# A change to a kernel

A Trainium2 kernel in Tile for eight cores. Each change is traced through the code before it is run; then its result is given, and at the end why.

## The inputs

From the reference program:

~~~python
D_MODEL = 1024
BATCH = 1
SEQ = 1024
DEPTH = 1
GM_WIDTH = D_MODEL
GM_GROUPS = 8
GM_GROUP_DIM = GM_WIDTH // GM_GROUPS
GM_CHUNK = 128
SSM_D_INNER = 2 * D_MODEL
SSM_HEAD_DIM = 64
SSM_HEADS = SSM_D_INNER // SSM_HEAD_DIM
SSM_GROUPS = 8
SSM_HEADS_PER_GROUP = SSM_HEADS // SSM_GROUPS
SSM_STATE = 128
SSM_CONV = 4
SSM_CHUNK = 128
SSM_CONV_DIM = SSM_D_INNER + 2 * SSM_GROUPS * SSM_STATE
N_BRANCH = 2
SPLITS = (
    GM_WIDTH,
    2 * GM_WIDTH,
    3 * GM_WIDTH,
    3 * GM_WIDTH + SSM_D_INNER,
    3 * GM_WIDTH + SSM_D_INNER + SSM_CONV_DIM,
    3 * GM_WIDTH + SSM_D_INNER + SSM_CONV_DIM + SSM_HEADS,
    3 * GM_WIDTH + SSM_D_INNER + SSM_CONV_DIM + SSM_HEADS + D_MODEL,
)
N_IN = 3 * GM_WIDTH + SSM_D_INNER + SSM_CONV_DIM + SSM_HEADS + N_BRANCH * D_MODEL
EPS = 1e-6
kernel_name = "hybrid_gmlp_ssd_gated_merge"
_drawn_inputs = setup_float32
def setup_float32(seed: int = 0) -> dict:
    key = jax.random.key(0)
    ks = jax.random.split(key, 24)
    nrm = jax.random.normal
    L, D = DEPTH, D_MODEL
    dt0 = jnp.exp(jax.random.uniform(ks[10], (L, SSM_HEADS), minval=np.log(1e-3), maxval=np.log(1e-1)))
    return {
        "x": nrm(ks[0], (BATCH, SEQ, D), jnp.float32),
        "c": nrm(ks[1], (BATCH, D), jnp.float32),
        "ada_w": nrm(ks[2], (L, D, 3 * D), jnp.float32) * D ** -0.5,
        "ada_b": 0.01 * nrm(ks[3], (L, 3 * D), jnp.float32),
        "norm_w": 1.0 + 0.1 * nrm(ks[4], (L, D), jnp.float32),
        "w_in": nrm(ks[5], (L, D, N_IN), jnp.float32) * D ** -0.5,
        "gm_ln_w": 1.0 + 0.1 * nrm(ks[6], (L, GM_WIDTH), jnp.float32),
        "gm_ln_b": 0.01 * nrm(ks[7], (L, GM_WIDTH), jnp.float32),
        "gm_ws": nrm(ks[8], (L, GM_GROUPS, GM_CHUNK, GM_CHUNK), jnp.float32) * GM_CHUNK ** -0.5,
        "gm_bs": 1.0 + 0.1 * nrm(ks[9], (L, GM_GROUPS, GM_CHUNK), jnp.float32),
        "conv_w": nrm(ks[11], (L, SSM_CONV, SSM_CONV_DIM), jnp.float32) * SSM_CONV ** -0.5,
        "conv_b": 0.01 * nrm(ks[12], (L, SSM_CONV_DIM), jnp.float32),
        "dt_bias": dt0 + jnp.log(-jnp.expm1(-dt0)),
        "a_log": jnp.log(jax.random.uniform(ks[13], (L, SSM_HEADS), minval=1.0, maxval=16.0)),
        "d_skip": 1.0 + 0.1 * nrm(ks[14], (L, SSM_HEADS), jnp.float32),
        "ssm_norm_w": 1.0 + 0.1 * nrm(ks[15], (L, SSM_D_INNER), jnp.float32),
        "w_proj_a": nrm(ks[16], (L, GM_WIDTH, D), jnp.float32) * GM_WIDTH ** -0.5,
        "w_proj_b": nrm(ks[17], (L, SSM_D_INNER, D), jnp.float32) * SSM_D_INNER ** -0.5,
        "w_out": nrm(ks[18], (L, D, D), jnp.float32) * D ** -0.5,
        "final_norm_w": 1.0 + 0.1 * nrm(ks[19], (D,), jnp.float32),
    }
def setup_float32(seed=0):
    import zlib
    import numpy as np
    out = dict(_drawn_inputs(seed))
    spreads = {}
    factors = {'ada_b': 5.493,
     'gm_ln_w': 3.422,
     'gm_ln_b': 39.527,
     'conv_b': 24.003,
     'd_skip': 20.294,
     'gm_bs': 2.72}
    for name, (base, spread) in spreads.items():
        noise = np.random.default_rng([zlib.crc32(name.encode()), seed]).standard_normal(out[name].shape)
        drawn = base * np.exp(spread * noise) if base else spread * noise
        out[name] = __import__('jax').numpy.asarray(drawn.astype(out[name].dtype))
    for name, factor in factors.items():
        out[name] = (out[name] * factor).astype(out[name].dtype)
    return out
def setup_inputs():
    return {k: jnp.asarray(v).astype(jnp.bfloat16) for k, v in setup_float32(0).items()}
~~~

## The kernel

This version passes the check below.

~~~python
import concourse.bass as bass
import concourse.tile as tile
from concourse import mybir
from concourse.masks import make_identity
A = mybir.AluOpType
F = mybir.ActivationFunctionType
bf = mybir.dt.bfloat16
f32 = mybir.dt.float32
GRP = [list(range(8))]
R8 = ("core_a", "core_b", "hbm")
EPS = 1e-6
def input_shard_spec():
    return {
        "gm_ln_w": (None, R8),
        "gm_ln_b": (None, R8),
        "gm_ws": (None, R8, None, None),
        "gm_bs": (None, R8, None),
        "dt_bias": (None, R8),
        "a_log": (None, R8),
        "d_skip": (None, R8),
        "ssm_norm_w": (None, R8),
    }
def kernel(tc, ins, outs):
    nc = tc.nc
    V, S, T, P = nc.vector, nc.scalar, nc.tensor, nc.gpsimd
    nc_allow = nc.allow_low_precision("bf16 operands, fp32 accumulation") if hasattr(nc, "allow_low_precision") else None
    x = ins["x"][0]
    w_in = ins["w_in"][0]
    out = outs[0][0]
    SY = nc.sync
    ACTE = mybir.EngineType.Activation
    def after(late, early, why):
        tc.add_manual_dep(late.ins, early.ins.name, mybir.DependencyInfo(mybir.DependencyClass.Sync, mybir.DependencyReason.DATA), reason=why)
    with tc.sbuf_pool(name="sb", bufs=1) as sb, tc.sbuf_pool(name="wk", bufs=2) as wk, tc.psum_pool(name="mmp", bufs=3) as mmp:
        warm = sb.tile([128, 512], bf, name="warm")
        V.memset(warm[:], 0.0)
        cn = sb.tile([16, 128], bf, name="cn")
        S.dma_start(out=cn[0:8, :], in_=ins["c"][0].rearrange("(k p) -> k p", p=128))
        S.dma_start(out=cn[8:16, :], in_=ins["norm_w"][0].rearrange("(k p) -> k p", p=128))
        xt = sb.tile([128, 8, 1024], bf, name="xt", tag="big1")
        for j in range(2):
            SY.dma_start(out=xt[:, j, :], in_=x[j * 128:(j + 1) * 128, :])
        pid = SY.partition_id()
        w_v = w_in.rearrange("(k p) c -> p k c", p=128)
        ada_v = ins["ada_w"][0].rearrange("(k p) n -> p k n", p=128)
        ada = sb.tile([128, 8, 384], bf, name="ada", tag="ada")
        adab = sb.tile([1, 384], bf, name="adab")
        SY.dma_start(out=ada[:, :, 0:256], in_=ada_v[:, :, bass.ds(pid * 256, 256)])
        SY.dma_start(out=adab[:, 0:256], in_=ins["ada_b"][:, bass.ds(pid * 256, 256)])
        for j in range(2, 4):
            SY.dma_start(out=xt[:, j, :], in_=x[j * 128:(j + 1) * 128, :])
        def wload(tile_ap, base, mul):
            return SY.dma_start(out=tile_ap, in_=w_v[:, :, bass.ds(pid * mul + base, tile_ap.shape[-1])])
        w_xbc = sb.tile([128, 8, 512], bf, name="w_xbc", tag="wx")
        w_tok = sb.tile([128, 8, 388], bf, name="w_tok")
        w_cm = sb.tile([128, 4, 8, 128], bf, name="w_cm")
        wload(w_xbc[:, :, 384:512], 8192, 128)
        ident = sb.tile([128, 128], bf, name="ident")
        make_identity(nc, ident[:])
        id8 = sb.tile([8, 8], f32, name="id8")
        make_identity(nc, id8[:])
        mhalf = sb.tile([128, 8], f32, name="mhalf")
        P.memset(mhalf[:], -0.5)
        xbc = sb.tile([128, 4, 3 + 1024], bf, name="xbc", tag="xbc")
        P.memset(xbc[:, :, 0:3], 0.0)
        hT = sb.tile([128, 8, 1024], bf, name="hT", tag="big2")
        cvo = sb.tile([128, 4, 1024], bf, name="cvo")
        szt = sb.tile([128, 8, 256], bf, name="szt")
        vg = sb.tile([128, 8, 128], bf, name="vg")
        gu = sb.tile([128, 1024], bf, name="gu")
        ug = sb.tile([128, 1024], bf, name="ug")
        S1 = sb.tile([128, 8, 3, 128], bf, name="S1")
        S2 = sb.tile([128, 8, 2, 128], bf, name="S2")
        def rsqrt(dst, src, scale, bias, n):
            tmp = wk.tile([128, 8], f32, name="rsq")
            V.tensor_scalar(tmp[:, 0:n], src, scale, bias, A.mult, A.add)
            P.tensor_tensor(dst, tmp[:, 0:n], mhalf[:, 0:n], A.pow)
        def gather(dst, src, pat):
            with tc.collective(replica_groups=GRP, shared_outs=[dst], sems=1) as cc:
                inc = cc.remote_dma_broadcast_einops(dst, src, remote_sem=cc.sems[0], repeat=pat)
                cc.wait_inc(cc.sems[0], inc, acquire=[dst])
        with tc.manual_schedule(engines={ACTE}):
            with tc.psum_pool(name="pa", bufs=1) as pa:
                mps = pa.tile([128, 512], f32, name="mps")
                for _ in range(10):
                    T.matmul(mps[:], lhsT=warm[:, 0:128], rhs=warm[:], start=True, stop=True)
                cnp = mmp.tile([128, 1024], bf, name="mm")
                T.transpose(cnp[:, 0:16], cn[:], ident[0:16, 0:16])
                cs = sb.tile([128, 8], bf, name="cs")
                S.activation(cs[:], cnp[:, 0:8], F.Silu)
                normw = sb.tile([128, 8], f32, name="normw")
                V.tensor_copy(normw[:], cnp[:, 8:16])
                mps = pa.tile([128, 512], f32, name="mps")
                for k in range(8):
                    T.matmul(mps[0:1, 0:256], lhsT=cs[:, k:k + 1], rhs=ada[:, k, 0:256], start=(k == 0), stop=(k == 7))
                mrow = sb.tile([1, 256], f32, name="mrow")
                mr = V.tensor_tensor(mrow[:], mps[0:1, 0:256], adab[:, 0:256], A.add)
                mall = sb.tile([8, 256], f32, name="mall")
                gather(mall[:], mrow[:], "R p f -> S (R p) f")
                ld = wload(w_xbc[:, :, 0:256], 5120, 256)
                after(ld, mr, "modulation row goes out first")
                wload(w_xbc[:, :, 256:384], 7168, 128)
                for j in range(4, 8):
                    SY.dma_start(out=xt[:, j, :], in_=x[j * 128:(j + 1) * 128, :])
                for j in range(2):
                    T.transpose(mps[:, j:16:2], mall[:, j * 128:(j + 1) * 128], id8[:])
                amul = sb.tile([128, 8], f32, name="amul")
                shf = sb.tile([128, 8], f32, name="shf")
                V.scalar_tensor_tensor(amul[:], mps[:, 8:16], 1.0, normw[:], A.add, A.mult)
                V.tensor_copy(shf[:], mps[:, 0:8])
                ss = sb.tile([128, 8, 2], f32, name="ss")
                sst = sb.tile([128, 8], f32, name="sst")
                rst = sb.tile([128, 8], f32, name="rst")
                xps = {}
                def xstats(h):
                    xps[h] = [pa.tile([128, 2, 512], bf, name=f"xps{q}") for q in range(4)]
                    for jj in range(4):
                        j = h * 4 + jj
                        junk = wk.tile([128, 1024], bf, name="junk")
                        S.activation(junk[:, 0:512], xt[:, j, 0:512], F.Square, accum_out=ss[:, j, 0:1])
                        V.scalar_tensor_tensor(junk[:, 512:1024], xt[:, j, 512:1024], 1.0, xt[:, j, 512:1024], A.mult, A.mult, accum_out=ss[:, j, 1:2])
                        V.tensor_tensor(sst[:, j:j + 1], ss[:, j, 0:1], ss[:, j, 1:2], A.add)
                        rsqrt(rst[:, j:j + 1], sst[:, j:j + 1], 1.0 / 1024, EPS, 1)
                        xs_ = wk.tile([128, 1024], bf, name="xsn")
                        V.tensor_scalar(xs_[:], xt[:, j, :], rst[:, j:j + 1], None, A.mult)
                        for k in range(8):
                            T.transpose(xps[h][k // 2][:, k % 2, jj * 128:(jj + 1) * 128], xs_[:, k * 128:(k + 1) * 128], ident[:])
                def xevac(h):
                    for k in range(8):
                        o = hT[:, k, h * 512:(h + 1) * 512]
                        if k % 2 == 0:
                            V.tensor_scalar(o, xps[h][k // 2][:, k % 2, :], amul[:, k:k + 1], shf[:, k:k + 1], A.mult, A.add)
                        else:
                            S.activation(o, xps[h][k // 2][:, k % 2, :], F.Identity, scale=amul[:, k:k + 1], bias=shf[:, k:k + 1])
                xstats(0)
                xevac(0)
                xstats(1)
                xevac(1)
            dtb = sb.tile([128, 3, 4], bf, name="dtb")
            for i, n in enumerate(("dt_bias", "a_log", "d_skip")):
                SY.dma_start(out=dtb[:, i, :], in_=ins[n][:].to_broadcast([128, 4]))
            cwb = sb.tile([128, 4, 5], bf, name="cwb")
            cw_v = ins["conv_w"][0].rearrange("t c -> c t")
            cb_v = ins["conv_b"][:].rearrange("o c -> c o")
            for i, (base, mul) in enumerate(((0, 256), (128, 256), (2048, 128), (3072, 128))):
                SY.dma_start(out=cwb[:, i, 0:4], in_=cw_v[bass.ds(pid * mul + base, 128), :])
                SY.dma_start(out=cwb[:, i, 4:5], in_=cb_v[bass.ds(pid * mul + base, 128), :])
            wload(w_tok[:, :, 384:388], 9216, 4)
            wload(w_tok[:, :, 256:384], 1024, 128)
            wload(w_cm[:, 0], 0, 128)
            wload(w_tok[:, :, 0:256], 3072, 256)
            wload(w_cm[:, 1], 2048, 128)
            wload(w_cm[:, 2], 9248, 128)
            wload(w_cm[:, 3], 10272, 128)
            SY.dma_start(out=ada[:, :, 256:384], in_=ada_v[:, :, bass.ds(pid * 128 + 2048, 128)])
            SY.dma_start(out=adab[:, 256:384], in_=ins["ada_b"][:, bass.ds(pid * 128 + 2048, 128)])
            gws = sb.tile([128, 128], bf, name="gws")
            SY.dma_start(out=gws[:], in_=ins["gm_ws"][0, 0])
            gbs = sb.tile([1, 128], bf, name="gbs")
            SY.dma_start(out=gbs[:], in_=ins["gm_bs"][0])
            lnwb = sb.tile([128, 2, 128], bf, name="lnwb")
            SY.dma_start(out=lnwb[:, 0, :], in_=ins["gm_ln_w"][:].to_broadcast([128, 128]))
            SY.dma_start(out=lnwb[:, 1, :], in_=ins["gm_ln_b"][:].to_broadcast([128, 128]))
            snw = sb.tile([128, 2], bf, name="snw")
            SY.dma_start(out=snw[:], in_=ins["ssm_norm_w"][0].rearrange("(i p) -> p i", p=128))
            wpa = sb.tile([128, 8, 1024], bf, name="wpa")
            wpb = sb.tile([128, 16, 1024], bf, name="wpb")
            wo = sb.tile([128, 8, 1024], bf, name="wo", tag="big1")
            for dst, src, n in ((wpa, "w_proj_a", 4), (wpb, "w_proj_b", 8), (wo, "w_out", 4)):
                v = ins[src][0].rearrange("(k p) c -> p k c", p=128)
                for i in range(n):
                    SY.dma_start(out=dst[:, i * 2:(i + 1) * 2, :], in_=v[:, i * 2:(i + 1) * 2, :])
            xown = sb.tile([128, 1024], bf, name="xown")
            SY.dma_start(out=xown[:], in_=x[bass.ds(pid * 128, 128), :])
            fnw = sb.tile([128, 1024], bf, name="fnw")
            SY.dma_start(out=fnw[:], in_=ins["final_norm_w"][:].unsqueeze(0).to_broadcast([128, 1024]))
            ones = sb.tile([128, 128], bf, name="ones")
            P.memset(ones[:], 1.0)
            U = sb.tile([128, 128], bf, name="U")
            P.affine_select(out=U[:], in_=ones[:], pattern=[[1, 128]], compare_op=A.is_ge, fill=0.0, base=0, channel_multiplier=-1)
            L = sb.tile([128, 128], bf, name="L")
            P.affine_select(out=L[:], in_=ones[:], pattern=[[-1, 128]], compare_op=A.is_gt, fill=0.0, base=0, channel_multiplier=1)
            cwf = sb.tile([128, 4, 5], f32, name="cwf")
            P.tensor_copy(cwf[:], cwb[:])
            snf = sb.tile([128, 2], f32, name="snf")
            P.tensor_copy(snf[:], snw[:])
            dskc = sb.tile([128, 2], f32, name="dskc")
            P.tensor_copy(dskc[0:64, :], dtb[0:64, 2, 0:4:2])
            P.tensor_copy(dskc[64:128, :], dtb[64:128, 2, 1:4:2])
            dgd = sb.tile([128, 2, 128], bf, name="dgd")
            for i in range(2):
                P.tensor_scalar(dgd[:, i, :], ident[:], dskc[:, i:i + 1], None, A.mult)
            pb = tc.psum_pool(name="pb", bufs=1)
            pbc = pb
            pb = pbc.__enter__()
            def proj_cm(w_ap, h, ps):
                for k in range(8):
                    T.matmul(ps[:], lhsT=w_ap(k), rhs=hT[:, k, h * 512:(h + 1) * 512], start=(k == 0), stop=(k == 7))
            def conv(i, h, eng):
                o = h * 512
                sfx = "p" if eng is P else ""
                acc = wk.tile([128, 512], bf, name="cacc" + sfx)
                eng.tensor_scalar(acc[:], xbc[:, i, o:o + 512], cwf[:, i, 0:1], cwf[:, i, 4:5], A.mult, A.add)
                for t in range(1, 4):
                    tm = wk.tile([128, 512], bf, name="ctmp" + sfx)
                    eng.tensor_scalar(tm[:], xbc[:, i, o + t:o + t + 512], cwf[:, i, t:t + 1], 0.0, A.mult, A.add)
                    a2 = wk.tile([128, 512], bf, name="cacc" + sfx)
                    eng.tensor_tensor(a2[:], acc[:], tm[:], A.add)
                    acc = a2
                return acc
            dtr = pb.tile([128, 8, 4], f32, name="cbp")
            for h in range(2):
                accs = []
                for i in (3, 2, 0, 1):
                    ps = mmp.tile([128, 512], f32, name="mm")
                    proj_cm(lambda k: w_xbc[:, k, i * 128:(i + 1) * 128], h, ps)
                    S.activation(xbc[:, i, 3 + h * 512:3 + (h + 1) * 512], ps[:], F.Identity)
                    accs.append((i, conv(i, h, P if i == 3 else V)))
                for i, acc in accs[1:] + accs[:1]:
                    S.activation(cvo[:, i, h * 512:(h + 1) * 512], acc[:], F.Silu)
                for c in range(h * 4, h * 4 + 4):
                    for k in range(8):
                        T.matmul(dtr[:, c, :], lhsT=hT[:, k, c * 128:(c + 1) * 128], rhs=w_tok[:, k, 384:388], start=(k == 0), stop=(k == 7))
            dt = sb.tile([128, 8, 4], f32, name="dt")
            V.tensor_tensor(dt[:], dtr[:], dtb[:, 0, :].unsqueeze(1).to_broadcast([128, 8, 4]), A.add)
            S.activation(dt[:], dt[:], F.Softplus)
            bst = sb.tile([128, 8, 6], f32, name="bst")
            for h in range(2):
                ps = mmp.tile([128, 4, 128], f32, name="mm")
                for q in range(4):
                    c = h * 4 + q
                    for k in range(8):
                        T.matmul(ps[:, q, :], lhsT=hT[:, k, c * 128:(c + 1) * 128], rhs=w_tok[:, k, 256:384], start=(k == 0), stop=(k == 7))
                S.activation(vg[:, h * 4:(h + 1) * 4, :], ps[:], F.Gelu_apprx_tanh)
                for c in range(h * 4, h * 4 + 4):
                    V.bn_stats(bst[:, c, :], vg[:, c, :])
            for h in range(2):
                psu = mmp.tile([128, 512], f32, name="mm")
                proj_cm(lambda k: w_cm[:, 0, k, :], h, psu)
                S.activation(gu[:, h * 512:(h + 1) * 512], psu[:], F.Gelu_apprx_tanh)
        bsa = sb.tile([128, 8, 48], f32, name="bsa")
        gather(bsa[:], bst[:].rearrange("p a b -> p (a b)"), "R p f -> S p R f")
        aneg = sb.tile([128, 4], f32, name="aneg")
        S.activation(aneg[:], dtb[:, 1, :], F.Exp)
        adt = sb.tile([128, 8, 4], f32, name="adt")
        V.scalar_tensor_tensor(adt[:], dt[:], -1.0, aneg[:].unsqueeze(1).to_broadcast([128, 8, 4]), A.mult, A.mult)
        ahi = sb.tile([128, 8, 4], bf, name="ahi")
        V.tensor_copy(ahi[:], adt[:])
        alo = sb.tile([128, 8, 4], bf, name="alo")
        V.tensor_tensor(alo[:], adt[:], ahi[:], A.subtract)
        cum = pb.tile([128, 3, 32], f32, name="csp")
        for q, m in enumerate((U, L, ones)):
            T.matmul(cum[:, q, :], lhsT=m[:], rhs=ahi[:].rearrange("p a b -> p (a b)"), start=True, stop=False)
            T.matmul(cum[:, q, :], lhsT=m[:], rhs=alo[:].rearrange("p a b -> p (a b)"), start=False, stop=True)
        ecum = sb.tile([128, 3, 8, 4], f32, name="ecum")
        S.activation(ecum[:].rearrange("p q a b -> p q (a b)"), cum[:], F.Exp)
        st32 = sb.tile([128, 256], f32, name="st32")
        stb = None
        r4 = lambda ap: ap.rearrange("p (r q) -> p r q", r=4)
        for c in range(8):
            tk = slice(c * 128, (c + 1) * 128)
            psz = mmp.tile([128, 512], f32, name="mm")
            for k in range(8):
                T.matmul(psz[:, 0:256], lhsT=hT[:, k, tk], rhs=w_tok[:, k, 0:256], start=(k == 0), stop=(k == 7))
            thz = wk.tile([128, 256], bf, name="thz")
            S.activation(thz[:], psz[:, 0:256], F.Tanh, scale=0.5)
            V.scalar_tensor_tensor(szt[:, c, :], thz[:], 1.0, psz[:, 0:256], A.add, A.mult)
            La = wk.tile([128, 4, 128], bf, name="La")
            P.tensor_tensor(La[:], L[:].unsqueeze(1).to_broadcast([128, 4, 128]), ahi[:, c, :].unsqueeze(2).to_broadcast([128, 4, 128]), A.mult)
            tp = pb.tile([128, 1024], bf, name="tp")
            for i in range(3):
                T.transpose(tp[:, i * 128:(i + 1) * 128], cvo[:, i, tk], ident[:])
            xd = wk.tile([128, 4, 64], bf, name="xd")
            V.tensor_tensor(xd[:], r4(tp[:, 0:256]), dt[:, c, :].unsqueeze(2).to_broadcast([128, 4, 64]), A.mult)
            btk = wk.tile([128, 128], bf, name="btk")
            S.copy(btk[:], tp[:, 256:384])
            xdd = wk.tile([128, 4, 64], bf, name="xdd")
            V.tensor_tensor(xdd[:], xd[:], ecum[:, 1, c, :].unsqueeze(2).to_broadcast([128, 4, 64]), A.mult)
            dif = pb.tile([128, 4, 128], f32, name="dif")
            for r in range(4):
                T.matmul(dif[:, r, :], lhsT=La[:, r, :], rhs=U[:], start=True, stop=True)
            E = wk.tile([128, 4, 128], bf, name="E")
            S.activation(E[:], dif[:], F.Exp)
            cbp = pb.tile([128, 128], f32, name="cbp")
            T.matmul(cbp[:], lhsT=cvo[:, 2, tk], rhs=cvo[:, 3, tk], start=True, stop=True)
            cbm = wk.tile([128, 128], bf, name="cbm")
            V.tensor_tensor(cbm[:], cbp[:], U[:], A.mult)
            M = wk.tile([128, 4, 128], bf, name="M")
            V.tensor_tensor(M[:], E[:], cbm[:].unsqueeze(1).to_broadcast([128, 4, 128]), A.mult)
            if c < 7:
                csp = pb.tile([128, 256], f32, name="csp")
                T.matmul(csp[:], lhsT=btk[:], rhs=xdd[:].rearrange("p r q -> p (r q)"), start=True, stop=True)
            yp = pb.tile([128, 512], f32, name="yp")
            for i in range(2):
                T.matmul(yp[:, i * 128:(i + 1) * 128], lhsT=cvo[:, i, tk], rhs=dgd[:, i, :], start=(i == 0), stop=False, skip_group_check=True)
            for r in range(4):
                T.matmul(yp[:, r * 64:(r + 1) * 64], lhsT=M[:, r, :], rhs=xd[:, r, :], start=False, stop=(r == 3 and c == 0), skip_group_check=True)
            if c > 0:
                T.matmul(yp[:, 256:512], lhsT=cvo[:, 3, tk], rhs=stb[:], start=False, stop=True, skip_group_check=True)
            if c < 7:
                if c == 0:
                    V.tensor_copy(st32[:], csp[:])
                else:
                    P.tensor_tensor(r4(st32[:]), r4(st32[:]), ecum[:, 2, c, :].unsqueeze(2).to_broadcast([128, 4, 64]), A.mult)
                    V.tensor_tensor(st32[:], st32[:], csp[:], A.add)
                stb = wk.tile([128, 256], bf, name="stb")
                P.tensor_copy(stb[:], st32[:])
            yz = wk.tile([128, 256], bf, name="yz")
            if c > 0:
                t1 = wk.tile([128, 256], f32, name="t1")
                V.tensor_tensor(r4(t1[:]), r4(yp[:, 256:512]), ecum[:, 0, c, :].unsqueeze(2).to_broadcast([128, 4, 64]), A.mult)
                t2 = wk.tile([128, 256], bf, name="t2")
                V.tensor_tensor(t2[:], t1[:], yp[:, 0:256], A.add)
                V.tensor_tensor(yz[:], t2[:], szt[:, c, :], A.mult)
            else:
                V.tensor_tensor(yz[:], yp[:, 0:256], szt[:, c, :], A.mult)
            junk2 = wk.tile([128, 256], bf, name="junk2", tag="junk")
            sy = wk.tile([128, 1], f32, name="sy")
            S.activation(junk2[:], yz[:], F.Square, scale=0.5, accum_out=sy[:])
            ry = wk.tile([128, 1], f32, name="ry")
            rsqrt(ry[:], sy[:], 1.0 / 256, EPS, 1)
            yn = wk.tile([128, 256], bf, name="yn")
            V.tensor_scalar(yn[:], yz[:], ry[:], 0.5, A.mult, A.mult)
            tp2 = pb.tile([128, 1024], bf, name="tp")
            for i in range(2):
                T.transpose(tp2[:, i * 128:(i + 1) * 128], yn[:, i * 128:(i + 1) * 128], ident[:])
            for i in range(2):
                S.activation(S2[:, c, i, :], tp2[:, i * 128:(i + 1) * 128], F.Identity, scale=snf[:, i:i + 1])
        for h in range(2):
            sl = slice(h * 512, (h + 1) * 512)
            psz = mmp.tile([128, 512], f32, name="mm")
            proj_cm(lambda k: w_cm[:, 1, k, :], h, psz)
            thg = wk.tile([128, 512], bf, name="thg")
            S.activation(thg[:], psz[:], F.Tanh, scale=0.5)
            gz = wk.tile([128, 512], bf, name="gz")
            V.scalar_tensor_tensor(gz[:], thg[:], 1.0, psz[:], A.add, A.mult)
            V.tensor_tensor(ug[:, sl], gu[:, sl], gz[:], A.mult)
        for g in range(2):
            for h in range(2):
                ps = mmp.tile([128, 512], f32, name="mm")
                proj_cm(lambda k: w_cm[:, 2 + g, k, :], h, ps)
                S.activation(S1[:, h * 4:(h + 1) * 4, 1 + g, :], ps[:].rearrange("p (c t) -> p c t", t=128), F.Tanh, scale=0.5)
        WT = sb.tile([128, 128], bf, name="WT")
        tpw = pb.tile([128, 1024], bf, name="tp")
        T.transpose(tpw[:, 0:128], gws[:], ident[:])
        V.scalar_tensor_tensor(WT[:], tpw[:, 0:128], 0.5, U[:], A.mult, A.mult)
        gbh = sb.tile([1, 128], bf, name="gbh")
        V.tensor_scalar(gbh[:], gbs[:], 0.5, None, A.mult)
        mv = sb.tile([128, 8, 2], f32, name="mv")
        for c in range(8):
            V.bn_aggr(mv[:, c, :], bsa[:, :, c * 6:(c + 1) * 6])
        rv = sb.tile([128, 8], f32, name="rv")
        rsqrt(rv[:], mv[:, :, 1], 1.0, EPS, 8)
        vn = sb.tile([128, 8, 128], bf, name="vn")
        for c in range(8):
            V.tensor_scalar(vn[:, c, :], vg[:, c, :], mv[:, c, 0:1], rv[:, c:c + 1], A.subtract, A.mult)
        V.tensor_tensor(vn[:], vn[:], lnwb[:, 0, :].unsqueeze(1).to_broadcast([128, 8, 128]), A.mult)
        V.tensor_tensor(vn[:], vn[:], lnwb[:, 1, :].unsqueeze(1).to_broadcast([128, 8, 128]), A.add)
        for h in range(2):
            ps = mmp.tile([128, 512], f32, name="mm")
            T.matmul(ps[:], lhsT=ones[0:1, :], rhs=gbh[:].unsqueeze(1).to_broadcast([1, 4, 128]), start=True, stop=False, skip_group_check=True)
            for q in range(4):
                T.matmul(ps[:, q * 128:(q + 1) * 128], lhsT=vn[:, h * 4 + q, :], rhs=WT[:], start=False, stop=(q == 3), skip_group_check=True)
            V.tensor_tensor(S1[:, h * 4:(h + 1) * 4, 0, :], ps[:].rearrange("p (c t) -> p c t", t=128), ug[:, h * 512:(h + 1) * 512].rearrange("p (c t) -> p c t", t=128), A.mult)
        gps = mmp.tile([128, 512], f32, name="mm")
        for k in range(8):
            T.matmul(gps[0:1, 0:128], lhsT=cs[:, k:k + 1], rhs=ada[:, k, 256:384], start=(k == 0), stop=(k == 7))
        grow = sb.tile([1, 128], bf, name="grow")
        V.tensor_tensor(grow[:], gps[0:1, 0:128], adab[:, 256:384], A.add)
        gall = sb.tile([1, 8, 128], bf, name="gall")
        gather(gall[:], grow[:], "R p f -> S p R f")
        gateb = sb.tile([128, 1024], bf, name="gateb")
        for n in range(2):
            ps = mmp.tile([128, 512], f32, name="mm")
            T.matmul(ps[:], lhsT=ones[0:1, :], rhs=gall[:, n * 4:(n + 1) * 4, :], start=True, stop=True)
            S.activation(gateb[:, n * 512:(n + 1) * 512], ps[:], F.Identity, scale=0.5)
        R1 = sb.tile([128, 8, 3, 128], bf, name="R1", tag="ada")
        R2 = sb.tile([128, 8, 2, 128], bf, name="R2", tag="xbc")
        def a2a(dst, src):
            with tc.collective(replica_groups=GRP, shared_outs=[dst], sems=1) as cc:
                inc = cc.remote_dma_broadcast_einops(dst.rearrange("p r a t -> p r (a t)"), src.rearrange("p r a t -> p r (a t)"), remote_sem=cc.sems[0], rearrange="R P S F -> S P R F")
                cc.wait_inc(cc.sems[0], inc, acquire=[dst])
        a2a(R1[:], S1[:])
        a2a(R2[:], S2[:])
        pbc.__exit__(None, None, None)
        mg = sb.tile([128, 8, 128], bf, name="mg")
        if True:
            mas = []
            for half in range(2):
                pA = mmp.tile([128, 4, 128], f32, name="mm")
                for jj in range(4):
                    j = half * 4 + jj
                    for q in range(8):
                        T.matmul(pA[:, jj, :], lhsT=wpa[:, q, j * 128:(j + 1) * 128], rhs=R1[:, q, 0, :], start=(q == 0), stop=(q == 7))
                ma = wk.tile([128, 4, 128], f32, name="ma", tag="xsn")
                V.scalar_tensor_tensor(ma[:], R1[:, half * 4:half * 4 + 4, 1, :], 1.0, pA[:], A.add, A.mult)
                mas.append(ma)
            for half in range(2):
                pB = mmp.tile([128, 4, 128], f32, name="mm")
                for jj in range(4):
                    j = half * 4 + jj
                    for q in range(16):
                        T.matmul(pB[:, jj, :], lhsT=wpb[:, q, j * 128:(j + 1) * 128], rhs=R2[:, q // 2, q % 2, :], start=(q == 0), stop=(q == 15))
                mb = wk.tile([128, 4, 128], f32, name="mb", tag="junk")
                V.scalar_tensor_tensor(mb[:], R1[:, half * 4:half * 4 + 4, 2, :], 1.0, pB[:], A.add, A.mult)
                V.tensor_tensor(mg[:, half * 4:half * 4 + 4, :], mas[half][:], mb[:], A.add)
            ov = sb.tile([128, 1024], f32, name="ov", tag="wx")
            so = sb.tile([128, 2], f32, name="so")
            for n in range(2):
                sl = slice(n * 512, (n + 1) * 512)
                po = mmp.tile([128, 512], f32, name="mm")
                for k in range(8):
                    T.matmul(po[:], lhsT=mg[:, k, :], rhs=wo[:, k, sl], start=(k == 0), stop=(k == 7))
                t3 = wk.tile([128, 512], f32, name="t3", tag="xsn")
                V.tensor_tensor(t3[:], po[:], gateb[:, sl], A.mult)
                V.tensor_tensor(ov[:, sl], t3[:], xown[:, sl], A.add)
                junk3 = wk.tile([128, 512], bf, name="junk3", tag="junk")
                S.activation(junk3[:], ov[:, sl], F.Square, accum_out=so[:, n:n + 1])
            sot = sb.tile([128, 1], f32, name="sot")
            V.tensor_tensor(sot[:], so[:, 0:1], so[:, 1:2], A.add)
            ro = sb.tile([128, 1], f32, name="ro")
            rsqrt(ro[:], sot[:], 1.0 / 1024, EPS, 1)
            fin = sb.tile([128, 1024], bf, name="fin")
            V.scalar_tensor_tensor(fin[:], ov[:], ro[:], fnw[:], A.mult, A.mult)
            fall = sb.tile([128, 8, 1024], bf, name="fall", tag="big2")
            gather(fall[:], fin[:], "R p f -> S p R f")
            SY.dma_start(out=out.rearrange("(r p) f -> p r f", p=128), in_=fall[:])
~~~

## The check

Each version is built for the chip and then run in the instruction-level simulator with its race detector on. The run must end, and the outputs must be finite and agree with the reference within bounds. A version can fail by a data race, a semaphore race, a deadlock, NaN or inf, wrong values, a read of memory that it has not written, or a refusal by the build. The simulator fills memory that was never written with NaN and refuses most reads of bytes that still belong to an earlier tile. Tile gives a tile its slot at its first write; tiles of one tag take their slots in the order in which the code first writes them, while other ready work may be reordered; a deadlock over slots is found when the kernel is built.

## Change 1, to the kernel above

~~~diff
--- before.py
+++ after.py
@@ -1,11 +1,15 @@
 import concourse.bass as bass
 import concourse.tile as tile
 from concourse import mybir
+from concourse.libnrt import PhysicalAddress, get_dma_mask_from_physical, logical_to_physical_core_id
 from concourse.masks import make_identity
 A = mybir.AluOpType
 F = mybir.ActivationFunctionType
 bf = mybir.dt.bfloat16
 f32 = mybir.dt.float32
+def chip_core(arm, r):
+    phys = logical_to_physical_core_id(arm.logical - arm.logical % 8 + r, arm.node_id_4)
+    return PhysicalAddress.from_phys(phys, node_id=arm.node_id_4)
 GRP = [list(range(8))]
 R8 = ("core_a", "core_b", "hbm")
 EPS = 1e-6
@@ -423,5 +427,15 @@
             fin = sb.tile([128, 1024], bf, name="fin")
             V.scalar_tensor_tensor(fin[:], ov[:], ro[:], fnw[:], A.mult, A.mult)
             fall = sb.tile([128, 8, 1024], bf, name="fall", tag="big2")
-            gather(fall[:], fin[:], "R p f -> S p R f")
-            SY.dma_start(out=out.rearrange("(r p) f -> p r f", p=128), in_=fall[:])
+            SY.dma_start(out=out[0:128, :], in_=fin[:])
+            with tc.collective(replica_groups=GRP, shared_outs=[fall[:]], sems=1) as cc:
+                for arm in tc.SwitchCoreId([mybir.EngineType.Pool]):
+                    rank = arm.logical % 8
+                    root = chip_core(arm, 0)
+                    if rank:
+                        cc.remote_dma(fall[:, rank, :], fin[:], remote_sem=cc.sems[0], pid=root.pnc, routing_id=root.rid, dma_engine_mask=get_dma_mask_from_physical(arm.pa.phys, root.phys))
+                    else:
+                        cc.wait_entry_barrier(synchronizes=[fall[:]])
+                        n = sum(get_dma_mask_from_physical(chip_core(arm, r).phys, root.phys).bit_count() for r in range(1, 8))
+                        cc.wait_inc(cc.sems[0], n, acquire=[fall[:]])
+            SY.dma_start(out=out[128:1024, :].rearrange("(r p) f -> p r f", p=128), in_=fall[:, 1:8, :])
~~~

### Trace

1. The diff, hunk by hunk.
 - Imports: adds `PhysicalAddress`, `get_dma_mask_from_physical`, `logical_to_physical_core_id`. No memory is touched.
 - `chip_core(arm, r)`: maps rank r of the arm's group of eight to a physical address. It is index arithmetic on `arm.logical`.
 - Tail: removes `gather(fall[:], fin[:], "R p f -> S p R f")` and the output DMA of all of `fall[:]`. `fall` keeps its shape [128, 8, 1024] bf16 and tag `big2`, which it shares with `hT`.
 - Tail: adds `SY.dma_start(out=out[0:128, :], in_=fin[:])`.
 - Tail: adds a collective with one semaphore and a `SwitchCoreId` on Pool. Ranks 1 to 7 issue one `remote_dma`; rank 0 waits for the barrier and for a count n.
 - Tail: adds an unconditional DMA `out[128:1024, :]` from `fall[:, 1:8, :]`.

2. What the removed block did. `gather` ran the same code on every core: each core broadcast its `fin` and executed `cc.wait_inc(cc.sems[0], inc, acquire=[dst])`. On each of the eight cores `fall[:, 0:8, :]` was thus filled by remote writes and acquired. Each core then stored a full 1024-row result. The waits that leave with it are the entry synchronisation and one `wait_inc` per core.

3. The new DMA of `fin`. `fin` is written by `V.scalar_tensor_tensor(fin[:], ov[:], ro[:], fnw[:], A.mult, A.mult)` before it, under that name, on all 128 partitions. `out[0:128, :]` is [128, 1024] bf16 and matches. On rank 0 the rows are tokens 0 to 127, since `xown` is `x[bass.ds(pid * 128, 128), :]`, so they are the right ones there. On rank 3 the same line puts tokens 384 to 511 into that core's rows 0 to 127. Only rank 0's copy can be a correct answer; which copies the comparison reads is not printed.

4. Shapes of the second output DMA. `out[128:1024, :]` has 896 rows, and `"(r p) f -> p r f"` with p=128 gives [128, 7, 1024]. `fall[:, 1:8, :]` is [128, 7, 1024]. Partition is dim 0 on the SBUF side and the last dim is contiguous, so the operand is legal. The two DRAM regions, rows 0 to 127 and 128 to 1023, are disjoint, so the two stores on the Sync queue need no order.

5. The arms by hand.
 - Rank 0: no send. `wait_entry_barrier(synchronizes=[fall[:]])`, then `wait_inc` for n, the sum over r = 1..7 of set mask bits.
 - Rank 1: `remote_dma(fall[:, 1, :], fin[:], ..., pid=root.pnc, routing_id=root.rid, ...)`. The destination core is rank 0.
 - Rank 4: the same into `fall[:, 4, :]` of rank 0.
 - Rank 7: the same into `fall[:, 7, :]` of rank 0.
 On rank 0, blocks 1 to 7 receive exactly one write each; block 0 receives none and is not read, as step 4's slice starts at 1.

6. Does n agree with the increments? The sender's mask is `get_dma_mask_from_physical(arm.pa.phys, root.phys)` and the receiver sums the same function over `chip_core(arm, r).phys, root.phys` for r = 1..7. The arguments match pair by pair if `arm.pa` is the core's own address. The Trainium skill's DMA page explains a completion count as one per participating engine, which fits counting mask bits. How the remote call scales it is not printed, so no fault is established here.

7. Can a sender write rank 0's `fall` while rank 0 still reads `hT` from the same slot? Senders print no wait of their own; rank 0 has an explicit barrier. The earlier collectives also print none before their broadcast, so the entry wait may sit inside the send call, with the explicit call for the core that sends nothing. The body of `remote_dma` is left out, and the question stays open without weighing on the verdict. On rank 0 the last `hT` readers are the `proj_cm` matmuls for `w_cm[:, 2 + g]`, far earlier than `fin`, and the send of every peer follows two all-to-alls that depend on rank 0's S1. S1's blocks 1 and 2 come from exactly those matmuls, and R1 feeds each peer's `fin`. So the data flow itself orders the `hT` reads before any such write.

8. The output store on rank 0. It reads blocks 1 to 7 after `wait_inc(..., acquire=[fall[:]])`, so it follows the seven landings. Rows 128·r onward come from rank r. Rank 0's output is correct.

9. The output store on ranks 1 to 7. It stands after the `with`, outside every arm, so each of these cores executes it. Who writes `fall[:, 1:8, :]` in the SBUF of rank 3? Its own `remote_dma` names `fall[:, 3, :]`, but `pid=root.pnc` sends those bytes to rank 0. Ranks 1, 2, 4 to 7 also send to rank 0 alone. Rank 0 sends nothing. No `acquire` and no local write exist on that arm. Therefore all 7 × 1024 × 2 = 14336 bytes per partition are unwritten as `fall`.

10. What lies there instead? `hT` is `[128, 8, 1024]` bf16 with tag `big2` in a pool with `bufs=1`, 16384 bytes per partition; `fall` has the same size and slot. On rank 3 the bytes are those that `xevac` wrote into `hT`. They belong to an earlier tile, and the simulator refuses such a read. Could a rule that only rank 0's output is compared rescue it? It would excuse the wrong rows of step 3, but not the read itself, which happens on the core. The dependency of the store on the `wait_inc` in rank 0's arm supplies no data here.

11. Remaining places. Space: `fall` is unchanged and no tile is added. Semaphore: `sems=1` is a fresh collective semaphore, waited on once, by one core, for the full total, so no partial increments can satisfy it early. `fin` is only read by both consumers. Pool issues the sends and touches SBUF only, no PSUM.

12. Weighing. The certain fault is on seven of eight cores, on every schedule: the store of `fall[:, 1:8, :]` reads bytes that nothing wrote for `fall` and that were last `hT`'s. If that read were tolerated, the other cores' outputs would be wrong values, a fault only if they are compared. The open points in steps 6 and 7 are hidden call behaviour and rank below. The forecast is a refused read of another tile's data at the final store on a rank other than 0; the main uncertainty is how strictly ownership is held on the cores that named `fall` only as a remote destination.

Verdict before the run: it reads memory that it has not written, or goes out of bounds (chance of passing: 27 in 100).

### Result

The version read memory that it had not written, or went out of bounds.

~~~text
concourse.bass_interp.WorkerFailure: Worker process crashed during simulation: 2 (exit code 1), 4 (exit code 1)
Worker 2 raised RuntimeError: Attempt to read data for sbuf tensor fall_1769 (id: 305) accessed memory that's potentially conflicting with
- hT_137 (line 70, id: 18)
(The other workers' errors are in this exception's `raised`, and on stderr.)
~~~

## Trying a fix

Steps 9 and 10 found this fault: workers 2 and 4, both nonzero ranks, read `fall_1769` where `hT_137` still owns the bytes. The store of `fall[:, 1:8, :]` has to run only on rank 0, so it moves into that arm, issued on Pool, the engine switched.

~~~diff
--- before.py
+++ after.py
@@ -439,3 +439,3 @@
                         n = sum(get_dma_mask_from_physical(chip_core(arm, r).phys, root.phys).bit_count() for r in range(1, 8))
                         cc.wait_inc(cc.sems[0], n, acquire=[fall[:]])
-            SY.dma_start(out=out[128:1024, :].rearrange("(r p) f -> p r f", p=128), in_=fall[:, 1:8, :])
+                        P.dma_start(out=out[128:1024, :].rearrange("(r p) f -> p r f", p=128), in_=fall[:, 1:8, :])
~~~

Ranks 1 to 7 no longer read `fall`. On rank 0 the store is a dependent inside the arm and waits for that arm's n, so all seven blocks have landed. Open risks are a plain DMA inside the collective's arm, the hidden scale of the remote count, and a comparison that also reads the other cores' outputs, whose rows 128 to 1023 stay unwritten. The last weighs most, but the change itself rests on rank 0's output alone. Chance of passing: 64 in 100.

The patched version passed the check.

The pass confirms that with the store in rank 0's arm the refused read is gone; it was not run on a chip. The patch cures the fault: seven cores no longer make the read. It gives up issue from the Sync queue. A second Pool switch after the `with` is another place, untested. The sentence before the patch that workers 2 and 4 read `fall_1769` goes too far: the printed read is worker 2's; worker 4's error is not printed.

## Why change 1 failed

The rule comes from the check: the simulator refuses most reads of bytes that still belong to an earlier tile, this store's among them, whatever other cores hold at that address. Before the change the removed `gather` protected the output DMA: every core received all eight blocks of `fall`, and the read waited on `acquire=[dst]`. After the change only rank 0's `fall` receives blocks, yet the store of `fall[:, 1:8, :]` stands after the arms and runs on all eight cores.

No wait holds the other cores back for good. A read after the join waits for the largest count over the arms, but the join pads the other arms up to it, so the store proceeds there without data.

On a chip (not run) by the code those cores would copy stale `hT` bytes into their own rows 128 to 1023. Rank 0's result is untouched, and the passing version never writes those rows elsewhere, so likely only the checker objects.

The trace in hindsight. The forecast was right; steps 9 and 10 decided it.

Step 7, "two all-to-alls that depend on rank 0's S1", is false: only `a2a(R1[:], S1[:])` sends S1; the other sends S2. The ordering it draws still holds through R1.

Step 11, "waited on once, by one core", is false: `wait_inc` only declares, and the store after the join waits on all eight cores, with seven padded. Step 2 errs the same way where it says that each core executed `cc.wait_inc` and counts it as a wait: in the removed block the output DMA that reads `fall` held the wait.

Steps 6 and 7 rested on unseen call bodies. The patched version keeps those lines, which settles both doubts for the simulator. It also keeps step 3's foreign rows 0 to 127 on ranks 1 to 7 and leaves their other rows unwritten, so those copies are likely not compared.

To carry over. When a gather to all cores becomes sends to one root, check every later read of the destination: a read after the arms runs on the senders too, and the padded count lets it through without any data having landed there.
